# A change to a kernel

A Trainium2 kernel in Tile for eight cores. Each change is traced through the code before it is run; then its result is given, and at the end why.

## The inputs

From the reference program:

~~~python
D_MODEL = 1024
BATCH = 1
SEQ = 512
DEPTH = 1
ML_HEADS = 4
ML_HEAD_DIM = 128
ML_WIDTH = ML_HEADS * ML_HEAD_DIM
ML_CHUNK = 128
CONV_WIDTH = 4
ATT_Q_HEADS = 8
ATT_KV_HEADS = 2
ATT_HEAD_DIM = 64
ATT_WIDTH = ATT_Q_HEADS * ATT_HEAD_DIM
ATT_KV_WIDTH = ATT_KV_HEADS * ATT_HEAD_DIM
WINDOW = 128
ROPE_THETA = 10000.0
D_MIX = ML_WIDTH + ATT_WIDTH
COL_SIZES = (2 * ML_WIDTH, ML_WIDTH, ML_WIDTH, ML_HEADS, ML_HEADS, ATT_WIDTH, ATT_KV_WIDTH, ATT_KV_WIDTH)
SPLIT_POINTS = tuple(sum(COL_SIZES[:i + 1]) for i in range(len(COL_SIZES) - 1))
D_IN_PROJ = sum(COL_SIZES)
N_GROUPS = 4
EXPERTS_PER_GROUP = 8
N_EXPERTS = N_GROUPS * EXPERTS_PER_GROUP
TOP_K_INNER = 2
D_EXPERT = 256
LN_EPS = 1e-5
ALPHA = (2.0 * DEPTH) ** 0.25
BETA = (8.0 * DEPTH) ** -0.25
kernel_name = "hymba_mlstm_swa_hiermoe_deepnorm"
~~~

The reference program's inputs, by name, type and shape, before any split over the cores:

~~~text
x: bfloat16 [1, 512, 1024]
w_in: bfloat16 [1, 1024, 2824]
conv_w: bfloat16 [1, 4, 1024]
conv_b: bfloat16 [1, 1024]
mlstm_gate_bias: bfloat16 [1, 2, 4]
mlstm_norm_w: bfloat16 [1, 512]
attn_sinks: bfloat16 [1, 8]
w_out: bfloat16 [1, 1024, 1024]
ln1_w: bfloat16 [1, 1024]
ln1_b: bfloat16 [1, 1024]
w_group_router: bfloat16 [1, 1024, 4]
b_group_router: bfloat16 [1, 4]
w_expert_router: bfloat16 [1, 1024, 32]
b_expert_router: bfloat16 [1, 32]
w_exp_gate: bfloat16 [1, 32, 1024, 256]
w_exp_up: bfloat16 [1, 32, 1024, 256]
w_exp_down: bfloat16 [1, 32, 256, 1024]
ln2_w: bfloat16 [1, 1024]
ln2_b: bfloat16 [1, 1024]
~~~

## The kernel

This version passes the check below. Parts that the changes do not touch are left out, as marked.

~~~python
import math
import ml_dtypes
import numpy as np
import concourse.bass as bass
from concourse import mybir
from concourse.libnrt import PhysicalAddress
from concourse.replica_groups import get_dma_mask_from_physical, logical_to_physical_core_id
AL = mybir.AluOpType
AF = mybir.ActivationFunctionType
BF = mybir.dt.bfloat16
F32 = mybir.dt.float32
ALPHA = 2.0 ** 0.25
EPS = 1e-5
CAP = 64
GROUPS = [list(range(8))]
def input_shard_spec():
    e = ("core_a", "core_b", "hbm")
    return {
        "w_exp_gate": (None, e, None, None),
        "w_exp_up": (None, e, None, None),
        "w_exp_down": (None, e, None, None),
    }
def _constants():
    ident = np.eye(128, dtype=np.float32)
    rot = np.zeros((128, 128), np.float32)
    for m in range(128):
        if m % 64 < 32:
            rot[m + 32, m] = -1.0
        else:
            rot[m - 32, m] = 1.0
    k, m = np.meshgrid(np.arange(128), np.arange(128), indexing="ij")
# ... lines 32 to 38 left out
    iota = np.tile(np.arange(CAP, dtype=np.float32)[None] + 1, (128, 1))
    tie = np.tile(0.125 * (np.arange(32, dtype=np.float32) % 4)[None], (128, 1))
# ... lines 41 to 51 left out
    for c in range(8):
        ok = band & (64 * c - 128 + j >= 0)
        am[c] = np.tile(np.where(ok, 0.0, -1e9), (2, 1))
# ... lines 55 to 64 left out
def kernel(tc, ins, outs):
# ... lines 66 to 72 left out
    ):
        n_names = [0]
        def T(shape, dt=BF, name=None, tag=None):
            n_names[0] += 1
            tag = tag or name or f"t{n_names[0]}"
            return sb.tile(shape, dt, name=f"{tag}_{n_names[0]}", tag=tag)
        def PS(shape=(128, 512), dt=F32, name=None):
            n_names[0] += 1
            return pp.tile(list(shape), dt, name=name or f"p{n_names[0]}", tag="bank")
        V, S, G, P = nc.vector, nc.scalar, nc.gpsimd, nc.tensor
        fill = T([128, 512], BF, "fill")
# ... lines 84 to 87 left out
        D = nc.sync
        D.dma_start(out=x_sb[:, 0], in_=ins["x"][0, 0:128, :])
        S.dma_start(out=cb[:, 0:128], in_=cb_d[:, 0:128])
        for c in range(1, 4):
            D.dma_start(out=x_sb[:, c], in_=ins["x"][0, 128 * c : 128 * c + 128, :])
        pid = nc.partition_id()
# ... lines 94 to 97 left out
        identf, utri, pairm = (cf[:, 128 * q : 128 * q + 128] for q in range(3))
        tie, quadm = cf[:, 512:544], cf[:, 544:672]
        W = ins["w_in"][0].rearrange("(k p) n -> p k n", p=128)
# ... lines 101 to 108 left out
        G.dma_start(out=gball[:], in_=ins["mlstm_gate_bias"][:, :, :])
# ... lines 110 to 130 left out
        WO = ins["w_out"][0]
# ... lines 132 to 140 left out
        G.dma_start(out=sink[0:64, :], in_=ins["attn_sinks"][0, 0:4].partition_broadcast(64))
        G.dma_start(out=sink[64:128, :], in_=ins["attn_sinks"][0, 4:8].partition_broadcast(64))
# ... lines 143 to 162 left out
        onesf = T([128, 128], F32, "onesf")
# ... lines 164 to 166 left out
        mhalf = T([128, 2], F32, "mhalf")
# ... lines 168 to 174 left out
        fa = T([128, 2, 8, 256], BF, "fa")
        G.memset(fa[:], 0.0)
        epsr = T([1, 3], F32, "epsr")
        V.memset(epsr[:], 0.0)
        V.memset(epsr[:, 1:2], EPS / ALPHA**2)
        S.preload_act_table_set("natural_log_exp_and_others")
        def warm(n, cols=512):
            if n == 0:
                return
            pf = PS()
            for _ in range(n):
                P.matmul(pf[:, 0:cols], lhsT=fill[:, 0:128], rhs=fill[:, 0:cols], start=True, stop=True, skip_group_check=True)
        def fills(bank, n):
            for _ in range(n):
                P.matmul(bank[:, 384:512], lhsT=fill[:, 0:128], rhs=fill[:, 0:128], start=True, stop=True, skip_group_check=True)
# ... lines 190 to 197 left out
        iob = T([128, 2, CAP], BF, "iob")
# ... lines 199 to 249 left out
        G.dma_start(out=wr[:, :, 0:4], in_=ins["w_group_router"][0].rearrange("(k p) n -> p k n", p=128))
        G.dma_start(out=wr[:, :, 4:36], in_=ins["w_expert_router"][0].rearrange("(k p) n -> p k n", p=128))
        G.dma_start(out=brow[:, 0:4], in_=ins["b_group_router"][:, :])
        G.dma_start(out=brow[:, 4:36], in_=ins["b_expert_router"][:, :])
# ... lines 254 to 267 left out
        tk = T([128, 512], F32, "tk")
# ... lines 269 to 278 left out
        LC = math.log(0.25 * 128.0 ** -0.5)
# ... lines 280 to 324 left out
        qkr = T([128, 448], BF, "qkr")
        def rope_mul(out, src, tab):
            t3 = cs[:, tab, 128:192].unsqueeze(1).to_broadcast([128, 4, 64])
            V.tensor_tensor(out[:, 0:256].rearrange("p (q t) -> p q t", t=64), src[:, 0:256].rearrange("p (q t) -> p q t", t=64), t3, AL.mult)
            V.tensor_tensor(out[:, 256:448], src[:, 256:448], cs[:, tab, :], AL.mult)
# ... lines 330 to 337 left out
        tq = T([128, 4, 64], F32, "tq")
# ... lines 339 to 360 left out
        og = T([128, 4, 64], F32, "og")
# ... lines 362 to 419 left out
        lnp = T([128, 2, 512], BF, "lnp")
        lnq = T([128, 2, 256], BF, "lnq")
# ... lines 422 to 455 left out
        with tc.collective(replica_groups=GROUPS, shared_outs=[rcv[:]], sems=1) as cc:
            (sem,) = cc.sems
            inc = cc.remote_dma_broadcast_einops(rcv[:], snd[:], remote_sem=sem, rearrange="R p S f -> S p R f")
            cc.wait_inc(sem, inc, acquire=[rcv[:]])
        ptA = T([128, 4, 128], BF, "ptA")
        ptB = T([64, 4, 128], BF, "ptB")
        V.tensor_copy(ptA[:], pt1[:])
        S.copy(ptB[:], pt2[:])
        py = PS()
# ... lines 465 to 472 left out
        V.tensor_copy(aT[:], po[:])
        def oproj(k, f, first, last):
            for n in range(2):
                P.matmul(
                    py[64 * n : 64 * n + 64, :],
                    lhsT=f,
                    rhs=wout[:, k, 512 * n : 512 * n + 512],
                    start=first,
                    stop=last,
                    skip_group_check=True,
                    tile_position=(0, 64 * n),
                )
        plc = PS((128, 8, 4), BF)
        for k in range(8):
            P.transpose(plc[:, k], lnrow[0:4, 128 * k : 128 * k + 128], ident[0:4, 0:4])
        lnc = T([128, 8, 4], F32, "lnc")
        S.copy(lnc[:], plc[:])
        mT = T([128, 4, 64], BF, "mT")
        rc4 = rcv[:].rearrange("p (h j) t -> p h j t", j=2)
        V.tensor_tensor(mT[:], rc4[:, :, 0, :], rc4[:, :, 1, :], AL.add)
        for q in range(4):
            oproj(q, mT[:, q], False, False)
        for q in range(4):
            oproj(4 + q, aT[:, q], False, q == 3)
        wrs = T([128, 2, 8, 36], F32, "wrs", tag="esb")
        for u in range(2):
            G.tensor_tensor(wrs[:, u], wr[:], lnc[:, :, u : u + 1].to_broadcast([128, 8, 36]), AL.mult)
        wrh = T([128, 2, 8, 36], BF, "wrh", tag="wsb")
        V.tensor_copy(wrh[:, 0], wrs[:, 0])
        V.tensor_tensor(wrh[:, 1], wrs[:, 0], wrh[:, 0], AL.subtract)
        wsum = T([128, 2, 36], F32, "wsum")
        V.reduce_sum(wsum[:], wrs[:].rearrange("p u k n -> p u n k"), mybir.AxisListType.X)
        zb = T([128, 512], BF, "zb", tag="r1")
        S.copy(zb[:], py[:])
        pc = PS((64, 2, 36))
        P.matmul(pc[:], lhsT=onesf[:, 0:64], rhs=wsum[:], start=True, stop=False, skip_group_check=True)
        P.matmul(pc[:, 1], lhsT=ones_r[:, 0:64], rhs=brow[:], start=False, stop=True, skip_group_check=True)
        cwb = T([64, 2, 36], F32, "cwb")
        S.copy(cwb[:], pc[:])
        px = PS((128, 4, 128), BF)
        for t in range(4):
            P.transpose(px[:, t], zb[:, 128 * t : 128 * t + 128], ident)
        zT = T([128, 4, 128], BF, "zT", tag="r2")
        S.copy(zT[:], px[:])
        pl = PS((64, 36))
        L = T([64, 36], F32, "L")
        def project():
            for n in range(2):
                for t in range(4):
                    for u in range(2):
                        P.matmul(
                            pl[:],
                            lhsT=zT[:, t, 64 * n : 64 * n + 64],
                            rhs=wrh[:, u, 4 * n + t, :],
                            start=(n == 0 and t == 0 and u == 0),
                            stop=(n == 1 and t == 3 and u == 1),
                        )
        def logits(mu, rs_):
            t36 = T([64, 36], F32, "t36")
            V.scalar_tensor_tensor(t36[:], cwb[:, 0], mu[0:64, 2:3], pl[:], AL.mult, AL.add)
            V.scalar_tensor_tensor(L[:], t36[:], rs_[0:64], cwb[:, 1], AL.mult, AL.add)
        def layer_norm(psum, mean, w, b, out, fills=(0, 0), eng=V, hook=None):
            cols = out.shape[-1]
            s6 = T([128, 6], F32, "s6")
            V.bn_stats(s6[:], psum)
            m4 = T([128, 4], F32, "m4")
            V.bn_aggr(m4[:, 0:2], s6[:])
            V.scalar_tensor_tensor(m4[:, 1:2], m4[:, 0:1], m4[:, 0:1], m4[:, 1:2], AL.mult, AL.add)
            V.tensor_scalar_mul(m4[:, 2:3], m4[:, 0:1], -1.0)
            warm(fills[0])
            pst = PS((128, 3))
            P.matmul(pst[:], lhsT=onesf[0:1, :], rhs=epsr[:], start=True, stop=False)
            P.matmul(pst[:], lhsT=mean, rhs=m4[:, 0:3], start=False, stop=True)
            warm(fills[1])
            if hook:
                project()
            mu = pst
            v = T([128, 1], F32, "v")
            V.tensor_scalar(v[:], mu[:, 0:1], mu[:, 2:3], mu[:, 1:2], AL.mult, AL.add)
            rs_ = T([128, 1], F32, "rs_")
            G.tensor_tensor(rs_[:], v[:], mhalf[:, 0:1], AL.pow)
            a = T([128, cols], F32, "a", tag="tk" if hook else ("tq" if eng is G else "og"))
            V.scalar_tensor_tensor(a[:], psum, mu[:, 0:1], w, AL.subtract, AL.mult)
            if hook:
                hook(mu, rs_)
            if eng is G:
                S.activation(a[:], a[:], AF.Copy, scale=rs_[:])
                return G.tensor_tensor(out, a[:], b, AL.add)
            return V.scalar_tensor_tensor(out, a[:], rs_[:], b, AL.mult, AL.add)
        x1 = T([128, 512], BF, "x1")
        layer_norm(py[:], pairm, lnp[:, 0], lnp[:, 1], x1[:], (0, 0), hook=logits)
        warm(4)
        xg = T([128, 4, 1024], BF, "xg")
        cg = T([128, 4, 32], BF, "cg")
        with tc.collective(replica_groups=GROUPS, shared_outs=[xg[:], cg[:]], sems=4) as cc:
            parts = ((0, 0, 512), (1, 0, 256), (1, 256, 512))
            xinc = []
            def send_x(n, lo, hi):
                xinc.append(
                    cc.remote_dma_broadcast_einops(
                        xg[:, :, 512 * n + lo : 512 * n + hi],
                        x1[64 * n : 64 * n + 64, lo:hi],
                        remote_sem=cc.sems[len(xinc)],
                        repeat="R (s p) f -> S (R p) s f",
                        sizes={"s": 4},
                    )
                )
# ... lines 580 to 609 left out
            V.tensor_scalar(comb[:], ee[:], es[:], rgs[:], AL.mult, AL.mult)
            cinc = cc.remote_dma_broadcast_einops(cg[:], comb[:], remote_sem=cc.sems[3], repeat="R (s p) f -> S (R p) s f", sizes={"s": 4})
            send_x(*parts[2])
            cc.wait_inc(cc.sems[3], cinc, acquire=[cg[:]])
            for t, (n, lo, hi) in enumerate(parts):
                cc.wait_inc(cc.sems[t], xinc[t], acquire=[xg[:, :, 512 * n + lo : 512 * n + hi]])
        warm(10)
        wc = T([128, 4, 4], BF, "wc")
        V.tensor_copy(wc[:], cg[:, :, bass.ds(pid * 4, 4)])
        msk = T([128, 4, 4], BF, "msk")
        msk_op = V.tensor_single_scalar(msk[:], wc[:], 0.0, AL.is_gt)
        sync = mybir.DependencyInfo(mybir.DependencyClass.Sync, mybir.DependencyReason.DATA)
        for q, (a_, b_) in enumerate(zip(eld, eld[3:])):
            tc.add_manual_dep(b_.ins, a_.ins.name, sync, reason="three loads in flight")
        tc.add_manual_dep(eld[3].ins, snd_op.ins.name, sync, reason="behind the mixer exchange")
        tc.add_manual_dep(eld[7].ins, msk_op.ins.name, sync, reason="behind the router's exchange")
        prk = PS((128, 4, 4))
        P.matmul(prk[:], lhsT=strict, rhs=msk[:], start=True, stop=False, skip_group_check=True)
        for s in range(3):
            P.matmul(
                prk[:, s + 1 : 4],
                lhsT=ones_b,
                rhs=msk[:, s : s + 1, :].to_broadcast([128, 3 - s, 4]),
                start=False,
                stop=(s == 2),
                skip_group_check=True,
            )
        val = T([128, 4, 4], F32, "val")
        valb = T([128, 4, 4], BF, "valb")
        V.scalar_tensor_tensor(valb[:], prk[:], 1.0, msk[:], AL.add, AL.mult)
        V.scalar_tensor_tensor(val[:], prk[:], 1.0, msk[:], AL.add, AL.mult)
        ma = T([128, 4, 32], BF, "ma")
        V.tensor_single_scalar(ma[:], cg[:], 0.0, AL.is_gt)
        pcn = PS((128, 128))
        P.matmul(pcn[:], lhsT=ones_b, rhs=ma[:], start=True, stop=True)
        def gather(sel, xe):
            pg = [PS((128, 2, 256)) for _ in range(4)]
            for b in pg:
                P.matmul(b[:], lhsT=fill[:, 0:128], rhs=fill[:], start=True, stop=False, skip_group_check=True)
            for s, d in [(s, d) for s in range(4) for d in range(6)] + [(s, d) for s in range(4) for d in (6, 7)]:
                P.matmul(pg[d // 2][:, d % 2], lhsT=xg[:, s, 128 * d : 128 * d + 128], rhs=sel[:, s], start=False, stop=(s == 3 and d % 2 == 1), skip_group_check=True)
            for d2 in range(4):
                if d2 % 2 == 0:
                    V.tensor_copy(xe[:, 2 * d2 : 2 * d2 + 2], pg[d2][:])
                else:
                    S.copy(xe[:, 2 * d2 : 2 * d2 + 2], pg[d2][:])
        def slot_select():
            sel = T([128, 4, 4, CAP], BF, "sel", tag="mrow")
            for s in range(4):
                V.tensor_tensor(
                    sel[:, s],
                    iob[:, 0:1].to_broadcast([128, 4, CAP]),
                    valb[:, s].unsqueeze(2).to_broadcast([128, 4, CAP]),
                    AL.is_equal,
                )
            return sel
        def slot_transpose(sel):
            selT = T([128, 2, 512], BF, "selT", tag="zrow")
            for st in range(2):
                pst = PS((128, 512), BF)
                for s in range(4):
                    P.transpose(pst[:, 128 * s : 128 * s + 128], sel[:, s, 2 * st : 2 * st + 2, :], ident)
                if st == 0:
                    V.tensor_copy(selT[:, st], pst[:])
                else:
                    S.copy(selT[:, st], pst[:])
            pw = PS((128, 2, 2))
            for st in range(2):
                for s in range(4):
                    P.matmul(pw[:, st], lhsT=sel[:, s, 2 * st : 2 * st + 2, :], rhs=wc[:, s, 2 * st : 2 * st + 2], start=(s == 0), stop=(s == 3), skip_group_check=True)
            wsl = T([128, 2], F32, "wsl")
            for u in range(2):
                V.tensor_scalar_mul(wsl[64 * u : 64 * u + 64, :], pw[64 * u : 64 * u + 64, :, u], 0.5 / ALPHA)
            return selT, wsl
        def gate_up(blocks, tag):
            nb = len(blocks)
            hT = T([128, nb, 2, CAP], BF, "hT" + tag)
            pgu = PS((128, 2, nb, 2, CAP))
            for u, (bg, bu, bx) in enumerate(blocks):
                for gu, w_ in ((0, bg), (1, bu)):
                    for ft in range(2):
                        for k in range(8):
                            P.matmul(
                                pgu[:, gu, u, ft],
                                lhsT=w_[:, k, 128 * ft : 128 * ft + 128],
                                rhs=bx[:, k],
                                start=(k == 0),
                                stop=(k == 7),
                                skip_group_check=True,
                            )
            th = T([128, nb, 2, CAP], F32, "th" + tag)
            S.activation(th[:], pgu[:, 0], AF.Tanh, scale=0.5)
            V.scalar_tensor_tensor(th[:], th[:], 1.0, pgu[:, 0], AL.add, AL.mult)
            V.tensor_tensor(hT[:], th[:], pgu[:, 1], AL.mult)
            return hT
        def expert_pair(xe, st):
            es_ = (2 * st, 2 * st + 1)
            return gate_up([(wg[:, e], wu[:, e], xe[:, :, 64 * e : 64 * e + 64]) for e in es_], str(st))
        def down_pair(hT, wsl, osb, st):
            for n in range(2):
                pd = PS()
                for ft in range(2):
                    for u in range(2):
                        P.matmul(
                            pd[64 * u : 64 * u + 64, :],
                            lhsT=hT[:, u, ft, :],
                            rhs=wd[:, 2 * st + u, ft, 512 * n : 512 * n + 512],
                            start=(ft == 0),
                            stop=(ft == 1),
                            skip_group_check=True,
                            tile_position=(0, 64 * u),
                        )
                if n == 0:
                    V.tensor_scalar_mul(osb[:, st, 0:512], pd[:], wsl[:, st : st + 1])
                else:
                    S.activation(osb[:, st, 512:1024], pd[:], AF.Copy, scale=wsl[:, st : st + 1])
        def scatter(selT, osb, n, s):
            pyy = PS()
            for st in range(2):
                P.matmul(
                    pyy[:],
                    lhsT=selT[:, st, 128 * s : 128 * s + 128],
                    rhs=osb[:, st, 512 * n : 512 * n + 512],
                    start=(st == 0),
                    stop=(st == 1),
                    skip_group_check=True,
                )
            return pyy
        sel = slot_select()
        xe = T([128, 8, 256], BF, "xe")
        gather(sel, xe)
        cnt = T([128, 32], F32, "cnt")
        V.reduce_sum(cnt[:], pcn[:].rearrange("p (s e) -> p e s", e=32), mybir.AxisListType.X)
        cnt2 = T([128, 32], F32, "cnt2")
        V.tensor_tensor(cnt2[:], cnt[:], tie, AL.add)
        cmx = T([128, 8], F32, "cmx")
        V.reduce_max(cmx[:], cnt2[:].rearrange("p (c e) -> p c e", e=4), mybir.AxisListType.X)
        oha = T([128, 8, 4], F32, "oha")
        V.tensor_tensor(oha[:], cnt2[:].rearrange("p (c e) -> p c e", e=4), cmx[:].unsqueeze(2).to_broadcast([128, 8, 4]), AL.is_ge)
        oh = T([128, 4], F32, "oh")
        V.tensor_copy(oh[:], oha[:, bass.ds(pid, 1), :].squeeze(1))
        ohi = T([1, 4], F32, "ohi")
        V.scalar_tensor_tensor(ohi[:], tie[0:1, 0:4], 8.0, oh[0:1, :], AL.mult, AL.mult)
# ... lines 753 to 755 left out
        ev = nc.values_load(eidx[0:1, 0:1], engines=[mybir.EngineType.SP], min_val=0, max_val=3)
        wg5 = T([128, 8, 256], BF, "wg5", tag="xT")
        wu5 = T([128, 8, 256], BF, "wu5", tag="xq")
        wd5 = T([128, 2, 1024], BF, "wd5")
        for t_, nm in ((wg5, "w_exp_gate"), (wu5, "w_exp_up"), (wd5, "w_exp_down")):
            D.dma_start(out=t_[:], in_=ins[nm][0, bass.ds(ev, 1)].rearrange("e (k p) n -> p (e k) n", p=128))
        ohb = oh[:].unsqueeze(1).to_broadcast([128, 4, 4])
        vo = T([128, 4, 4], F32, "vo")
        val5 = T([128, 4], BF, "val5")
        V.tensor_tensor(vo[:], val[:], ohb, AL.mult)
        with nc.allow_low_precision("one nonzero term"):
            V.reduce_sum(val5[:], vo[:], mybir.AxisListType.X)
        sel5 = T([128, 4, 2, CAP], BF, "sel5")
        for u in range(2):
            V.tensor_tensor(
                sel5[:, :, u],
                iob[:, 1:2].to_broadcast([128, 4, CAP]),
                val5[:].unsqueeze(2).to_broadcast([128, 4, CAP]),
                AL.is_equal,
            )
        wo5 = T([128, 4, 4], BF, "wo5")
        wc5 = T([128, 4], BF, "wc5")
        V.tensor_tensor(wo5[:], wc[:], ohb, AL.mult)
        with nc.allow_low_precision("one nonzero term"):
            V.reduce_sum(wc5[:], wo5[:], mybir.AxisListType.X)
        rem = T([1, 32], F32, "rem")
        V.scalar_tensor_tensor(rem[:], oha[0:1].rearrange("p c e -> p (c e)"), -float(CAP), cnt[0:1, :], AL.mult, AL.add)
        rmx = T([1, 1], F32, "rmx")
        V.reduce_max(rmx[:], rem[:], mybir.AxisListType.X)
        stp = T([1, 8], F32, "stp")
        V.tensor_scalar(stp[:], cf[0:1, 384:392], -1.0, float(CAP), AL.add, AL.mult)
        V.tensor_single_scalar(stp[:], stp[:], rmx[:], AL.is_lt)
        nblk = T([1, 1], mybir.dt.int32, "nblk")
        with nc.allow_low_precision("small exact integer"):
            V.reduce_sum(nblk[:], stp[:], mybir.AxisListType.X)
        nr = nc.values_load(nblk[0:1, 0:1], min_val=0, max_val=8)
        xe5 = T([128, 8, CAP], BF, "xe5")
        pg5 = PS((128, 8, CAP))
        for d in range(8):
            for s in range(4):
                P.matmul(pg5[:, d], lhsT=xg[:, s, 128 * d : 128 * d + 128], rhs=sel5[:, s, 0], start=(s == 0), stop=(s == 3), skip_group_check=True)
        S.copy(xe5[:], pg5[:])
        hT0 = expert_pair(xe, 0)
        selT, wsl = slot_transpose(sel)
        hT1 = expert_pair(xe, 1)
        pw5 = PS((128, 1))
        for s in range(4):
            P.matmul(pw5[:], lhsT=sel5[:, s], rhs=wc5[:, s : s + 1], start=(s == 0), stop=(s == 3))
        wsl5 = T([128, 1], F32, "wsl5")
        V.tensor_scalar_mul(wsl5[:], pw5[:], 0.5 / ALPHA)
        osb = T([128, 2, 1024], BF, "osb")
        down_pair(hT0, wsl, osb, 0)
        hT5 = gate_up([(wg5, wu5, xe5)], "5")
        down_pair(hT1, wsl, osb, 1)
        selT5 = T([128, 512], BF, "selT5")
        pst5 = PS((128, 512), BF)
        for s in range(4):
            P.transpose(pst5[:, 128 * s : 128 * s + 128], sel5[:, s], ident)
        S.copy(selT5[:], pst5[:])
        pd5 = PS()
        for ft in range(2):
            for n in range(2):
                P.matmul(
                    pd5[64 * n : 64 * n + 64, :],
                    lhsT=hT5[:, 0, ft, :],
                    rhs=wd5[:, ft, 512 * n : 512 * n + 512],
                    start=(ft == 0),
                    stop=(ft == 1),
                    skip_group_check=True,
                    tile_position=(0, 64 * n),
                )
        osb5 = T([128, 512], BF, "osb5")
        V.tensor_scalar_mul(osb5[:], pd5[:], wsl5[:])
        ys = T([128, 4, 1024], BF, "ys", tag="x_sb")
        yr = T([128, 4, 1024], BF, "yr", tag="wA")
        for s in range(4):
            pyy = [PS(), PS()]
            for st in range(2):
                for n in range(2):
                    P.matmul(
                        pyy[n][:],
                        lhsT=selT[:, st, 128 * s : 128 * s + 128],
                        rhs=osb[:, st, 512 * n : 512 * n + 512],
                        start=(st == 0),
                        stop=False,
                        skip_group_check=True,
                    )
            for n in range(2):
                r = slice(64 * n, 64 * n + 64)
                P.matmul(pyy[n][:], lhsT=selT5[r, 128 * s : 128 * s + 128], rhs=osb5[r, :], start=False, stop=True, skip_group_check=True, tile_position=(64 * n, 0))
            V.tensor_copy(ys[:, s, 0:512], pyy[0][:])
            S.copy(ys[:, s, 512:1024], pyy[1][:])
        def fold_norm(h, partials, out):
            z = PS((128, 256))
            for q in range(4):
                P.matmul(
                    z[32 * q : 32 * q + 32, :],
                    lhsT=ident[:, 64 * (q // 2) + 32 * h : 64 * (q // 2) + 32 * h + 32],
                    rhs=x1[:, 256 * (q % 2) : 256 * (q % 2) + 256],
                    start=True,
                    stop=False,
                    skip_group_check=True,
                    tile_position=(0, 32 * q),
                )
            for part in partials:
                for s in (2 * h, 2 * h + 1):
                    for q in range(4):
                        P.matmul(
                            z[32 * q : 32 * q + 32, :],
                            lhsT=fold[:, s, 32 * h : 32 * h + 32],
                            rhs=part[:, s, 256 * q : 256 * q + 256],
                            start=False,
                            stop=(s % 2 == 1 and part is partials[-1]),
                            skip_group_check=True,
                            tile_position=(0, 32 * q),
                        )
            layer_norm(z[:], quadm, lnq[:, 0], lnq[:, 1], out, eng=(G if h == 0 else V))
        def to_rank0(cc, sem, buf):
            inc = 0
            for arm in tc.SwitchCoreId([mybir.EngineType.Pool], n=128):
                base = arm.logical - arm.logical % 8
                phys = [logical_to_physical_core_id(base + r, arm.node_id_4) for r in range(8)]
                masks = [get_dma_mask_from_physical(phys[r], phys[0]) for r in range(8)]
                r = arm.logical % 8
                if r == 0:
                    cc.wait_inc(sem, sum(bin(m).count("1") for m in masks[1:]), acquire=[buf])
                else:
                    to = PhysicalAddress.from_phys(phys[0])
                    cc.remote_dma(
                        buf[:, r], buf[:, 0], remote_sem=sem, pid=to.pnc, routing_id=to.rid, dma_engine_mask=masks[r]
                    )
        def store(h, buf):
            o = outs[0][0].rearrange("(r h p) (q f) -> h q p r f", r=8, h=2, q=4)[h]
            for q in range(4):
                (D if q % 2 == 0 else S).dma_start(out=o[q], in_=buf[32 * q : 32 * q + 32])
        with tc.collective(replica_groups=GROUPS, shared_outs=[yr[:], fa[:]], sems=5) as cc:
            incs = []
            pieces = (slice(0, 2), slice(2, 3), slice(3, 4))
            for t, hs in enumerate(pieces):
                incs.append(
                    cc.remote_dma_broadcast_einops(
                        yr[:, hs], ys[:, hs], remote_sem=cc.sems[t], rearrange="R (S p) s f -> S (R p) s f", sizes={"S": 8}
                    )
                )
            for h in range(2):
                for t in ((0,), (1, 2))[h]:
                    cc.wait_inc(cc.sems[t], incs[t], acquire=[yr[:, pieces[t]]])
                fold_norm(h, [yr], fa[:, h, 0])
                to_rank0(cc, cc.sems[3 + h], fa[:, h])
        for h in range(2):
            store(h, fa[:, h])
        with tc.If(nr > 1):
            extra = T([128, 2, 4, 1024], BF, "extra", tag="wout")
            ysx, yrx = extra[:, 0], extra[:, 1]
            V.memset(ysx, 0.0)
            V.scalar_tensor_tensor(val[:], ohb, -float(CAP), val[:], AL.mult, AL.add)
            with tc.For_i(1, nr):
                V.tensor_scalar_add(val[:], val[:], -float(CAP))
                V.tensor_copy(valb[:], val[:])
                sel = slot_select()
                gather(sel, xe)
                selT, wsl = slot_transpose(sel)
                for st in range(2):
                    hT = expert_pair(xe, st)
                    down_pair(hT, wsl, osb, st)
                for n in range(2):
                    for s in range(4):
                        pyy = scatter(selT, osb, n, s)
                        V.tensor_tensor(ysx[:, s, 512 * n : 512 * n + 512], ysx[:, s, 512 * n : 512 * n + 512], pyy[:], AL.add)
            with tc.collective(replica_groups=GROUPS, shared_outs=[yrx], sems=1) as cc:
                (sem,) = cc.sems
                inc = cc.remote_dma_broadcast_einops(yrx, ysx, remote_sem=sem, rearrange="R (S p) s f -> S (R p) s f", sizes={"S": 8})
                cc.wait_inc(sem, inc, acquire=[yrx])
            with tc.collective(replica_groups=GROUPS, shared_outs=[fa[:]], sems=2) as cc:
                for h in range(2):
                    fin = T([128, 256], BF, f"fin{h}")
                    fold_norm(h, [yr, yrx], fin[:])
                    inc = cc.remote_dma_broadcast_einops(fa[:, h], fin[:], remote_sem=cc.sems[h], repeat="R p f -> S p R f")
                    cc.wait_inc(cc.sems[h], inc, acquire=[fa[:, h]])
            for h in range(2):
                store(h, fa[:, h])
~~~

## The check

Each version is built for the chip and then run in the instruction-level simulator with its race detector on. The run must end, and the outputs must be finite and agree with the reference within bounds. A version can fail by a data race, a semaphore race, a deadlock, NaN or inf, wrong values, a read of memory that it has not written, or a refusal by the build. The simulator fills memory that was never written with NaN and refuses most reads of bytes that still belong to an earlier tile. Tile gives a tile its slot at its first write; tiles of one tag take their slots in the order in which the code first writes them, while other ready work may be reordered; a deadlock over slots is found when the kernel is built. The race detector takes semaphore waits and drains, with what follows from them, as order. Queue order serves between TensorE's matmuls and transposes, except in the row-tile case below; on another engine it does not order a compute instruction's write after an earlier compute instruction's read, whatever the distance. It also counts as data races, when nothing orders them, two engines on one PSUM bank and 32-partition quadrant, reads included; two matmuls from different row tiles of one tiling mode into one bank and quadrant; and two Pool instructions in which different Q7 cores both read or both write the same 16 partitions, the cores being counted from each operand's start partition. A wait on an engine's compute instruction covers its earlier compute instructions. Most reads of SBUF or PSUM bytes last written under another tensor's name are refused, padding included.

## Change 1, to the kernel above

~~~diff
--- before.py
+++ after.py
@@ -12,6 +12,7 @@
 ALPHA = 2.0 ** 0.25
 EPS = 1e-5
 CAP = 64
+EXT = 32
 GROUPS = [list(range(8))]
 def input_shard_spec():
     e = ("core_a", "core_b", "hbm")
@@ -494,6 +495,27 @@
             oproj(q, mT[:, q], False, False)
         for q in range(4):
             oproj(4 + q, aT[:, q], False, q == 3)
+        def norm_stats(psum):
+            s6 = T([128, 6], F32, "s6")
+            V.bn_stats(s6[:], psum)
+            m4 = T([128, 4], F32, "m4")
+            V.bn_aggr(m4[:, 0:2], s6[:])
+            V.scalar_tensor_tensor(m4[:, 1:2], m4[:, 0:1], m4[:, 0:1], m4[:, 1:2], AL.mult, AL.add)
+            V.tensor_scalar_mul(m4[:, 2:3], m4[:, 0:1], -1.0)
+            return m4
+        def norm_scale(psum, m4, mean, w, tag):
+            mu = PS((128, 3))
+            P.matmul(mu[:], lhsT=onesf[0:1, :], rhs=epsr[:], start=True, stop=False)
+            P.matmul(mu[:], lhsT=mean, rhs=m4[:, 0:3], start=False, stop=True)
+            v = T([128, 1], F32, "v")
+            V.tensor_scalar(v[:], mu[:, 0:1], mu[:, 2:3], mu[:, 1:2], AL.mult, AL.add)
+            rs_ = T([128, 1], F32, "rs_")
+            G.tensor_tensor(rs_[:], v[:], mhalf[:, 0:1], AL.pow)
+            a = T([128, w.shape[-1]], F32, "a", tag=tag)
+            V.scalar_tensor_tensor(a[:], psum, mu[:, 0:1], w, AL.subtract, AL.mult)
+            return mu, rs_, a
+        def norm_apply(scaled, b, out):
+            return V.scalar_tensor_tensor(out, scaled[2][:], scaled[1][:], b, AL.mult, AL.add)
         wrs = T([128, 2, 8, 36], F32, "wrs", tag="esb")
         for u in range(2):
             G.tensor_tensor(wrs[:, u], wr[:], lnc[:, :, u : u + 1].to_broadcast([128, 8, 36]), AL.mult)
@@ -502,6 +524,7 @@
         V.tensor_tensor(wrh[:, 1], wrs[:, 0], wrh[:, 0], AL.subtract)
         wsum = T([128, 2, 36], F32, "wsum")
         V.reduce_sum(wsum[:], wrs[:].rearrange("p u k n -> p u n k"), mybir.AxisListType.X)
+        m4 = norm_stats(py[:])
         zb = T([128, 512], BF, "zb", tag="r1")
         S.copy(zb[:], py[:])
         pc = PS((64, 2, 36))
@@ -509,6 +532,8 @@
         P.matmul(pc[:, 1], lhsT=ones_r[:, 0:64], rhs=brow[:], start=False, stop=True, skip_group_check=True)
         cwb = T([64, 2, 36], F32, "cwb")
         S.copy(cwb[:], pc[:])
+        x1 = T([128, 512], BF, "x1")
+        sc = norm_scale(py[:], m4, pairm, lnp[:, 0], "tk")
         px = PS((128, 4, 128), BF)
         for t in range(4):
             P.transpose(px[:, t], zb[:, 128 * t : 128 * t + 128], ident)
@@ -516,51 +541,20 @@
         S.copy(zT[:], px[:])
         pl = PS((64, 36))
         L = T([64, 36], F32, "L")
-        def project():
-            for n in range(2):
-                for t in range(4):
-                    for u in range(2):
-                        P.matmul(
-                            pl[:],
-                            lhsT=zT[:, t, 64 * n : 64 * n + 64],
-                            rhs=wrh[:, u, 4 * n + t, :],
-                            start=(n == 0 and t == 0 and u == 0),
-                            stop=(n == 1 and t == 3 and u == 1),
-                        )
-        def logits(mu, rs_):
-            t36 = T([64, 36], F32, "t36")
-            V.scalar_tensor_tensor(t36[:], cwb[:, 0], mu[0:64, 2:3], pl[:], AL.mult, AL.add)
-            V.scalar_tensor_tensor(L[:], t36[:], rs_[0:64], cwb[:, 1], AL.mult, AL.add)
-        def layer_norm(psum, mean, w, b, out, fills=(0, 0), eng=V, hook=None):
-            cols = out.shape[-1]
-            s6 = T([128, 6], F32, "s6")
-            V.bn_stats(s6[:], psum)
-            m4 = T([128, 4], F32, "m4")
-            V.bn_aggr(m4[:, 0:2], s6[:])
-            V.scalar_tensor_tensor(m4[:, 1:2], m4[:, 0:1], m4[:, 0:1], m4[:, 1:2], AL.mult, AL.add)
-            V.tensor_scalar_mul(m4[:, 2:3], m4[:, 0:1], -1.0)
-            warm(fills[0])
-            pst = PS((128, 3))
-            P.matmul(pst[:], lhsT=onesf[0:1, :], rhs=epsr[:], start=True, stop=False)
-            P.matmul(pst[:], lhsT=mean, rhs=m4[:, 0:3], start=False, stop=True)
-            warm(fills[1])
-            if hook:
-                project()
-            mu = pst
-            v = T([128, 1], F32, "v")
-            V.tensor_scalar(v[:], mu[:, 0:1], mu[:, 2:3], mu[:, 1:2], AL.mult, AL.add)
-            rs_ = T([128, 1], F32, "rs_")
-            G.tensor_tensor(rs_[:], v[:], mhalf[:, 0:1], AL.pow)
-            a = T([128, cols], F32, "a", tag="tk" if hook else ("tq" if eng is G else "og"))
-            V.scalar_tensor_tensor(a[:], psum, mu[:, 0:1], w, AL.subtract, AL.mult)
-            if hook:
-                hook(mu, rs_)
-            if eng is G:
-                S.activation(a[:], a[:], AF.Copy, scale=rs_[:])
-                return G.tensor_tensor(out, a[:], b, AL.add)
-            return V.scalar_tensor_tensor(out, a[:], rs_[:], b, AL.mult, AL.add)
-        x1 = T([128, 512], BF, "x1")
-        layer_norm(py[:], pairm, lnp[:, 0], lnp[:, 1], x1[:], (0, 0), hook=logits)
+        for n in range(2):
+            for t in range(4):
+                for u in range(2):
+                    P.matmul(
+                        pl[:],
+                        lhsT=zT[:, t, 64 * n : 64 * n + 64],
+                        rhs=wrh[:, u, 4 * n + t, :],
+                        start=(n == 0 and t == 0 and u == 0),
+                        stop=(n == 1 and t == 3 and u == 1),
+                    )
+        norm_apply(sc, lnp[:, 1], x1[:])
+        t36 = T([64, 36], F32, "t36")
+        V.scalar_tensor_tensor(t36[:], cwb[:, 0], sc[0][0:64, 2:3], pl[:], AL.mult, AL.add)
+        V.scalar_tensor_tensor(L[:], t36[:], sc[1][0:64], cwb[:, 1], AL.mult, AL.add)
         warm(4)
         xg = T([128, 4, 1024], BF, "xg")
         cg = T([128, 4, 32], BF, "cg")
@@ -614,15 +608,19 @@
             for t, (n, lo, hi) in enumerate(parts):
                 cc.wait_inc(cc.sems[t], xinc[t], acquire=[xg[:, :, 512 * n + lo : 512 * n + hi]])
         warm(10)
-        wc = T([128, 4, 4], BF, "wc")
-        V.tensor_copy(wc[:], cg[:, :, bass.ds(pid * 4, 4)])
         msk = T([128, 4, 4], BF, "msk")
-        msk_op = V.tensor_single_scalar(msk[:], wc[:], 0.0, AL.is_gt)
+        msk_op = V.tensor_single_scalar(msk[:], cg[:, :, bass.ds(pid * 4, 4)], 0.0, AL.is_gt)
         sync = mybir.DependencyInfo(mybir.DependencyClass.Sync, mybir.DependencyReason.DATA)
         for q, (a_, b_) in enumerate(zip(eld, eld[3:])):
             tc.add_manual_dep(b_.ins, a_.ins.name, sync, reason="three loads in flight")
         tc.add_manual_dep(eld[3].ins, snd_op.ins.name, sync, reason="behind the mixer exchange")
         tc.add_manual_dep(eld[7].ins, msk_op.ins.name, sync, reason="behind the router's exchange")
+        def gather_banks():
+            pg = [PS((128, 2, 256)) for _ in range(4)]
+            for b in pg:
+                P.matmul(b[:], lhsT=fill[:, 0:128], rhs=fill[:], start=True, stop=False, skip_group_check=True)
+            return pg
+        banks = gather_banks()
         prk = PS((128, 4, 4))
         P.matmul(prk[:], lhsT=strict, rhs=msk[:], start=True, stop=False, skip_group_check=True)
         for s in range(3):
@@ -634,6 +632,8 @@
                 stop=(s == 2),
                 skip_group_check=True,
             )
+        wc = T([128, 4, 4], BF, "wc")
+        V.tensor_copy(wc[:], cg[:, :, bass.ds(pid * 4, 4)])
         val = T([128, 4, 4], F32, "val")
         valb = T([128, 4, 4], BF, "valb")
         V.scalar_tensor_tensor(valb[:], prk[:], 1.0, msk[:], AL.add, AL.mult)
@@ -642,10 +642,7 @@
         V.tensor_single_scalar(ma[:], cg[:], 0.0, AL.is_gt)
         pcn = PS((128, 128))
         P.matmul(pcn[:], lhsT=ones_b, rhs=ma[:], start=True, stop=True)
-        def gather(sel, xe):
-            pg = [PS((128, 2, 256)) for _ in range(4)]
-            for b in pg:
-                P.matmul(b[:], lhsT=fill[:, 0:128], rhs=fill[:], start=True, stop=False, skip_group_check=True)
+        def gather(sel, xe, pg):
             for s, d in [(s, d) for s in range(4) for d in range(6)] + [(s, d) for s in range(4) for d in (6, 7)]:
                 P.matmul(pg[d // 2][:, d % 2], lhsT=xg[:, s, 128 * d : 128 * d + 128], rhs=sel[:, s], start=False, stop=(s == 3 and d % 2 == 1), skip_group_check=True)
             for d2 in range(4):
@@ -681,10 +678,10 @@
             for u in range(2):
                 V.tensor_scalar_mul(wsl[64 * u : 64 * u + 64, :], pw[64 * u : 64 * u + 64, :, u], 0.5 / ALPHA)
             return selT, wsl
-        def gate_up(blocks, tag):
+        def gate_up(blocks, tag, w=CAP):
             nb = len(blocks)
-            hT = T([128, nb, 2, CAP], BF, "hT" + tag)
-            pgu = PS((128, 2, nb, 2, CAP))
+            hT = T([128, nb, 2, w], BF, "hT" + tag)
+            pgu = PS((128, 2, nb, 2, w))
             for u, (bg, bu, bx) in enumerate(blocks):
                 for gu, w_ in ((0, bg), (1, bu)):
                     for ft in range(2):
@@ -697,7 +694,7 @@
                                 stop=(k == 7),
                                 skip_group_check=True,
                             )
-            th = T([128, nb, 2, CAP], F32, "th" + tag)
+            th = T([128, nb, 2, w], F32, "th" + tag)
             S.activation(th[:], pgu[:, 0], AF.Tanh, scale=0.5)
             V.scalar_tensor_tensor(th[:], th[:], 1.0, pgu[:, 0], AL.add, AL.mult)
             V.tensor_tensor(hT[:], th[:], pgu[:, 1], AL.mult)
@@ -737,7 +734,7 @@
             return pyy
         sel = slot_select()
         xe = T([128, 8, 256], BF, "xe")
-        gather(sel, xe)
+        gather(sel, xe, banks)
         cnt = T([128, 32], F32, "cnt")
         V.reduce_sum(cnt[:], pcn[:].rearrange("p (s e) -> p e s", e=32), mybir.AxisListType.X)
         cnt2 = T([128, 32], F32, "cnt2")
@@ -765,12 +762,12 @@
         V.tensor_tensor(vo[:], val[:], ohb, AL.mult)
         with nc.allow_low_precision("one nonzero term"):
             V.reduce_sum(val5[:], vo[:], mybir.AxisListType.X)
-        sel5 = T([128, 4, 2, CAP], BF, "sel5")
-        for u in range(2):
+        sel5 = T([128, 4, 4, EXT], BF, "sel5")
+        for u in range(4):
             V.tensor_tensor(
                 sel5[:, :, u],
-                iob[:, 1:2].to_broadcast([128, 4, CAP]),
-                val5[:].unsqueeze(2).to_broadcast([128, 4, CAP]),
+                iob[:, 1:2, 0:EXT].to_broadcast([128, 4, EXT]),
+                val5[:].unsqueeze(2).to_broadcast([128, 4, EXT]),
                 AL.is_equal,
             )
         wo5 = T([128, 4, 4], BF, "wo5")
@@ -779,7 +776,7 @@
         with nc.allow_low_precision("one nonzero term"):
             V.reduce_sum(wc5[:], wo5[:], mybir.AxisListType.X)
         rem = T([1, 32], F32, "rem")
-        V.scalar_tensor_tensor(rem[:], oha[0:1].rearrange("p c e -> p (c e)"), -float(CAP), cnt[0:1, :], AL.mult, AL.add)
+        V.scalar_tensor_tensor(rem[:], oha[0:1].rearrange("p c e -> p (c e)"), -float(EXT), cnt[0:1, :], AL.mult, AL.add)
         rmx = T([1, 1], F32, "rmx")
         V.reduce_max(rmx[:], rem[:], mybir.AxisListType.X)
         stp = T([1, 8], F32, "stp")
@@ -789,8 +786,8 @@
         with nc.allow_low_precision("small exact integer"):
             V.reduce_sum(nblk[:], stp[:], mybir.AxisListType.X)
         nr = nc.values_load(nblk[0:1, 0:1], min_val=0, max_val=8)
-        xe5 = T([128, 8, CAP], BF, "xe5")
-        pg5 = PS((128, 8, CAP))
+        xe5 = T([128, 8, EXT], BF, "xe5")
+        pg5 = PS((128, 8, EXT))
         for d in range(8):
             for s in range(4):
                 P.matmul(pg5[:, d], lhsT=xg[:, s, 128 * d : 128 * d + 128], rhs=sel5[:, s, 0], start=(s == 0), stop=(s == 3), skip_group_check=True)
@@ -805,26 +802,26 @@
         V.tensor_scalar_mul(wsl5[:], pw5[:], 0.5 / ALPHA)
         osb = T([128, 2, 1024], BF, "osb")
         down_pair(hT0, wsl, osb, 0)
-        hT5 = gate_up([(wg5, wu5, xe5)], "5")
+        hT5 = gate_up([(wg5, wu5, xe5)], "5", EXT)
         down_pair(hT1, wsl, osb, 1)
         selT5 = T([128, 512], BF, "selT5")
         pst5 = PS((128, 512), BF)
         for s in range(4):
             P.transpose(pst5[:, 128 * s : 128 * s + 128], sel5[:, s], ident)
         S.copy(selT5[:], pst5[:])
-        pd5 = PS()
+        pd5 = PS((128, 256))
         for ft in range(2):
-            for n in range(2):
+            for q in range(4):
                 P.matmul(
-                    pd5[64 * n : 64 * n + 64, :],
+                    pd5[32 * q : 32 * q + 32, :],
                     lhsT=hT5[:, 0, ft, :],
-                    rhs=wd5[:, ft, 512 * n : 512 * n + 512],
+                    rhs=wd5[:, ft, 256 * q : 256 * q + 256],
                     start=(ft == 0),
                     stop=(ft == 1),
                     skip_group_check=True,
-                    tile_position=(0, 64 * n),
+                    tile_position=(0, 32 * q),
                 )
-        osb5 = T([128, 512], BF, "osb5")
+        osb5 = T([128, 256], BF, "osb5")
         V.tensor_scalar_mul(osb5[:], pd5[:], wsl5[:])
         ys = T([128, 4, 1024], BF, "ys", tag="x_sb")
         yr = T([128, 4, 1024], BF, "yr", tag="wA")
@@ -840,12 +837,20 @@
                         stop=False,
                         skip_group_check=True,
                     )
-            for n in range(2):
-                r = slice(64 * n, 64 * n + 64)
-                P.matmul(pyy[n][:], lhsT=selT5[r, 128 * s : 128 * s + 128], rhs=osb5[r, :], start=False, stop=True, skip_group_check=True, tile_position=(64 * n, 0))
+            for q in range(4):
+                r = slice(32 * q, 32 * q + 32)
+                P.matmul(
+                    pyy[q // 2][:, 256 * (q % 2) : 256 * (q % 2) + 256],
+                    lhsT=selT5[r, 128 * s : 128 * s + 128],
+                    rhs=osb5[r, :],
+                    start=False,
+                    stop=(q % 2 == 1),
+                    skip_group_check=True,
+                    tile_position=(32 * q, 0),
+                )
             V.tensor_copy(ys[:, s, 0:512], pyy[0][:])
             S.copy(ys[:, s, 512:1024], pyy[1][:])
-        def fold_norm(h, partials, out):
+        def fold_half(h, partials):
             z = PS((128, 256))
             for q in range(4):
                 P.matmul(
@@ -869,7 +874,7 @@
                             skip_group_check=True,
                             tile_position=(0, 32 * q),
                         )
-            layer_norm(z[:], quadm, lnq[:, 0], lnq[:, 1], out, eng=(G if h == 0 else V))
+            return z
         def to_rank0(cc, sem, buf):
             inc = 0
             for arm in tc.SwitchCoreId([mybir.EngineType.Pool], n=128):
@@ -888,32 +893,40 @@
             o = outs[0][0].rearrange("(r h p) (q f) -> h q p r f", r=8, h=2, q=4)[h]
             for q in range(4):
                 (D if q % 2 == 0 else S).dma_start(out=o[q], in_=buf[32 * q : 32 * q + 32])
-        with tc.collective(replica_groups=GROUPS, shared_outs=[yr[:], fa[:]], sems=5) as cc:
+        with tc.collective(replica_groups=GROUPS, shared_outs=[yr[:], fa[:]], sems=6) as cc:
             incs = []
-            pieces = (slice(0, 2), slice(2, 3), slice(3, 4))
-            for t, hs in enumerate(pieces):
+            for t in range(4):
                 incs.append(
                     cc.remote_dma_broadcast_einops(
-                        yr[:, hs], ys[:, hs], remote_sem=cc.sems[t], rearrange="R (S p) s f -> S (R p) s f", sizes={"S": 8}
+                        yr[:, t : t + 1], ys[:, t : t + 1], remote_sem=cc.sems[t], rearrange="R (S p) s f -> S (R p) s f", sizes={"S": 8}
                     )
                 )
-            for h in range(2):
-                for t in ((0,), (1, 2))[h]:
-                    cc.wait_inc(cc.sems[t], incs[t], acquire=[yr[:, pieces[t]]])
-                fold_norm(h, [yr], fa[:, h, 0])
-                to_rank0(cc, cc.sems[3 + h], fa[:, h])
+            def arrived(h):
+                for t in (2 * h, 2 * h + 1):
+                    cc.wait_inc(cc.sems[t], incs[t], acquire=[yr[:, t : t + 1]])
+            arrived(0)
+            z0 = fold_half(0, [yr])
+            sc0 = norm_scale(z0[:], norm_stats(z0[:]), quadm, lnq[:, 0], "tq")
+            arrived(1)
+            z1 = fold_half(1, [yr])
+            m1 = norm_stats(z1[:])
+            norm_apply(sc0, lnq[:, 1], fa[:, 0, 0])
+            to_rank0(cc, cc.sems[4], fa[:, 0])
+            sc1 = norm_scale(z1[:], m1, quadm, lnq[:, 0], "og")
+            norm_apply(sc1, lnq[:, 1], fa[:, 1, 0])
+            to_rank0(cc, cc.sems[5], fa[:, 1])
         for h in range(2):
             store(h, fa[:, h])
         with tc.If(nr > 1):
             extra = T([128, 2, 4, 1024], BF, "extra", tag="wout")
             ysx, yrx = extra[:, 0], extra[:, 1]
             V.memset(ysx, 0.0)
-            V.scalar_tensor_tensor(val[:], ohb, -float(CAP), val[:], AL.mult, AL.add)
+            V.scalar_tensor_tensor(val[:], ohb, -float(EXT), val[:], AL.mult, AL.add)
             with tc.For_i(1, nr):
                 V.tensor_scalar_add(val[:], val[:], -float(CAP))
                 V.tensor_copy(valb[:], val[:])
                 sel = slot_select()
-                gather(sel, xe)
+                gather(sel, xe, gather_banks())
                 selT, wsl = slot_transpose(sel)
                 for st in range(2):
                     hT = expert_pair(xe, st)
@@ -929,7 +942,8 @@
             with tc.collective(replica_groups=GROUPS, shared_outs=[fa[:]], sems=2) as cc:
                 for h in range(2):
                     fin = T([128, 256], BF, f"fin{h}")
-                    fold_norm(h, [yr, yrx], fin[:])
+                    z = fold_half(h, [yr, yrx])
+                    norm_apply(norm_scale(z[:], norm_stats(z[:]), quadm, lnq[:, 0], "tq"), lnq[:, 1], fin[:])
                     inc = cc.remote_dma_broadcast_einops(fa[:, h], fin[:], remote_sem=cc.sems[h], repeat="R p f -> S p R f")
                     cc.wait_inc(cc.sems[h], inc, acquire=[fa[:, h]])
             for h in range(2):
~~~

### Trace

1. Hunks, in order.
 - `EXT = 32`: a constant.
 - `norm_stats`, `norm_scale`, `norm_apply`: `layer_norm` split in three; SBUF tags `s6`, `m4`, `v`, `rs_`, a passed tag for `a`; one bank for `mu`.
 - Router block: stats moved before `zb`, scale before `px`, projection inlined.
 - `msk` reads `cg` directly; `wc` is written later.
 - `gather_banks`: four banks filled before `prk`.
 - `gate_up` gets width `w`.
 - `sel5` [128,4,4,32], `rem` with EXT, `xe5` and `pg5` 32 wide.
 - `pd5` [128,256] by four column tiles; `osb5` [128,256].
 - Scatter of the extra expert: four matmuls by row tiles, two per `pyy` bank.
 - Final exchange: six semaphores, pieces of one `s`, norms interleaved.
 - Overflow branch: `-float(EXT)`, new helper calls.

2. First norm. Does anything read before a write? `norm_stats(py[:])` follows both `oproj` loops, so `py` is complete in tracked order. `m4` columns 0:2 come from `bn_aggr`, column 2 from `tensor_scalar_mul`; the matmul reads `m4[:, 0:3]`. `epsr` and `onesf` belong to earlier code. `S.copy(zb[:], py[:])` shares the bank with `bn_stats`; Tile orders same-bank accesses of two engines. `t36` takes one PSUM tensor, `pl`, and `mu` as a pointer scalar, which the Trainium skill's PSUM page does not count among the tensor inputs. Legal, with writers ahead of readers.

3. Banks there: live together are `py`, `pc`, `mu`, `px`, `pl`, five. `mu` is written before `px` and last read by `t36`, whose other inputs are `cwb` and `pl`. None of those needs a bank that `mu` blocks unless the pool has fewer than six or so; the pool line is left out, but each later `gather` already opened four banks with `pcn` alive. No cycle appears in the printed lines.

4. `msk` and `wc`. `cg` is acquired by `cc.wait_inc(cc.sems[3], cinc, acquire=[cg[:]])` before either. `wc` is next read in `valb`'s successors, `slot_transpose` and `wo5`, all after its new place. `eld[7]` still hangs on `msk_op`. This closes at the new `V.tensor_copy(wc[:], ...)`.

5. `gather_banks`. Four banks hold the fill; then `prk` and `pcn` take two more, six in all. Could a start in `prk` clear bits of `pg`? Each `PS` tile is padded to a bank, so no. The gather's matmuls keep `start=False` and add where the fill matmul set the bits, over all 512 columns and 128 partitions. `pcn` is released by `cnt`, which does not wait for the gather. In the loop the helper's fill matmuls, with `start=True`, run on each trip.

6. Slot arithmetic. The value row `iob[:, 1:2, 0:EXT]` is [128,1,32], broadcast to [128,4,32] for the four `s`. The contents of `iob` are left out; the old code used the same row for the second 64 slots, so the first 32 of it stand for slots 65 to 96. With count 100: `rem` is 100 - 32 = 68, above 64, so `stp` has two ones (0 and 64) and `nr` = 2, one loop trip. Before the loop `val` is lowered by 32 and in the trip by 64, so slots 97 to 100 become 1 to 4; slots 65 to 96 become -31 to 0 and match nothing. With count 96, `rem` = 64 is not below, one block, no trip. Counting is consistent.

7. Extra expert's shapes. `sel5[:, s]` is 4 × 32 = 128 columns, so `pw5` [128,1] and each transpose into `pst5` are full, giving four copies of 32 slots over the partitions. `pg5` is 8 × 32 × 4 = 1024 bytes, `pgu` 512 bytes. `pd5`: q = 0 writes partitions 0–31 at tile (0,0), q = 1 partitions 32–63 at (0,32), q = 3 partitions 96–127 at (0,96). Each is a different quadrant, and the skill's PSUM page calls groups in different quadrants independent, so q = 1's start does not clear q = 0's bits. `wsl5` repeats the weight in each copy. Correct.

8. Scatter of `osb5`. Does the order between its matmuls hold? For s = 0 the first four matmuls use 128 rows. Then
 - q = 0: rows 0–31, `tile_position=(0, 0)`, output `pyy[0][:, 0:256]`;
 - q = 1: rows 32–63, `tile_position=(32, 0)`, output `pyy[0][:, 256:512]`;
 - q = 2: rows 64–95, (64, 0), `pyy[1][:, 0:256]`;
 - q = 3: rows 96–127, (96, 0), `pyy[1][:, 256:512]`.

 Each output covers all 128 partitions, hence four quadrants. q = 0 and q = 1 are both 32-row tiles of the same mode, adjacent in issue, into one bank and the same quadrants. Disjoint columns do not help: the Trainium skill's PSUM page says that different row tiles may not access one bank at the same time and that software must order them, with a collision measured on the chip.

9. Is there a line that orders them? Neither reads the other's output, no other engine's instruction lies between them, and no manual dependency is added. Tile gives these two TensorE instructions queue order only, which the check accepts except across row tiles of one mode in one bank and quadrant. The replaced code put rows 0–63 into `pyy[0]` and rows 64–127 into `pyy[1]`, one row tile per bank; that separation is gone. `V.tensor_copy(ys[:, s, 0:512], pyy[0][:])` waits only after both. The pairs (0,1) and (2,3) repeat for s = 1, 2, 3: eight unordered pairs, on every schedule.

10. Remaining places. Six semaphores: 0 to 3 for the pieces, 4 and 5 for `to_rank0`, with waits of `incs[t]` on matching indices. `arrived(1)` precedes `norm_apply(sc0)`, but all four sends precede both, so no core waits for a later send. `sc1`'s `rs_` is first written after `norm_apply(sc0)` in code order, so a one-slot tag does not cycle; `a` uses `tq` and `og`. In the overflow branch each half's scale is applied before the next half begins. `fa[:, h, 0]` is written before `to_rank0`.

11. Weighing. The new norms, banks and slot counts hold up on the printed lines. The certain fault is the scatter: two row tiles of one mode into one PSUM bank and quadrant, with no semaphore between them. It lies before the final exchange and on the unconditional path. The race detector is expected to report this as a PSUM conflict between matmuls.

Verdict before the run: it fails with a data race (chance of passing: 4 in 100).

### Result

The version failed with a data race.

~~~text
concourse.bass_interp.WorkerRaceCondition: Worker process crashed during simulation: 1 (exit code 1), 2 (exit code 1), 3 (exit code 1), 4 (exit code 1), 5 (exit code 1), 6 (exit code 1), 7 (exit code 1), 8 (exit code 1)
Worker 1 raised bass_rust.PsumBankConflict: PSUM bank conflict (core 0): PE WRITE(p222_1253) and the earlier PE WRITE(p222_1253) both use PSUM bank 7, partitions 0-31, and nothing orders them: the earlier instruction is PE instruction #1255 and engine PE is only synchronized with PE instructions through #1245. PSUM collision: two Tensor Engine matmuls from different row tiles (stationary operands at SBUF partitions 0 and 32, tiling mode 32x128) write the same PSUM bank quadrant (partitions 0-127 and 0-127) without ordering. The PE array runs different row tiles of one tiling mode concurrently; [cut]
Prior Instruction I-1259 :  PE Matmult wait:S[DVE_88]>=141 out=[dt.float32@p222_1253_set:[[512, 128], [1, 256]]] in=[dt.bfloat16@osb5_219_1249_set:[[256, 32], [1, 256]], dt.bfloat16@selT5_216_1233_set:[[512, 32], [1, 128]]] start_tensor_calc=False stop_tensor_calc=False tile_size=(32, 128) tile_position=(0, 0) ldweights=False  layer=timed_kernel
Current Instruction I-1260 :  PE Matmult out=[dt.float32@p222_1253_set+256:[[512, 128], [1, 256]]] in=[dt.bfloat16@osb5_219_1249_set+8192:[[256, 32], [1, 256]], dt.bfloat16@selT5_216_1233_set+16384:[[512, 32], [1, 128]]] start_tensor_calc=False stop_tensor_calc=True tile_size=(32, 128) tile_position=(32, 0) ldweights=False  update:S[PE_88]+=6 layer=timed_kernel
Prior Instruction Traceback:
File "kernel.py", line 842, in kernel
P.matmul(
~~~

## Trying a fix

Steps 8 and 9 found it. Instructions I-1259 and I-1260 are the s = 0 scatter matmuls q = 0 and q = 1, at tiles (0, 0) and (32, 0), both writing p222 in bank 7. The fix tried here is one 64-row tile per bank; the message's tail is cut.

~~~diff
--- before.py
+++ after.py
@@ -822,6 +822,9 @@
                     tile_position=(0, 32 * q),
                 )
-        osb5 = T([128, 256], BF, "osb5")
-        V.tensor_scalar_mul(osb5[:], pd5[:], wsl5[:])
+        osb5 = T([128, 512], BF, "osb5")
+        V.memset(osb5[:], 0.0)
+        for q in range(4):
+            r = slice(32 * q, 32 * q + 32)
+            V.tensor_scalar_mul(osb5[r, 256 * (q % 2) : 256 * (q % 2) + 256], pd5[r, :], wsl5[r, :])
         ys = T([128, 4, 1024], BF, "ys", tag="x_sb")
         yr = T([128, 4, 1024], BF, "yr", tag="wA")
@@ -838,15 +841,7 @@
                         skip_group_check=True,
                     )
-            for q in range(4):
-                r = slice(32 * q, 32 * q + 32)
-                P.matmul(
-                    pyy[q // 2][:, 256 * (q % 2) : 256 * (q % 2) + 256],
-                    lhsT=selT5[r, 128 * s : 128 * s + 128],
-                    rhs=osb5[r, :],
-                    start=False,
-                    stop=(q % 2 == 1),
-                    skip_group_check=True,
-                    tile_position=(32 * q, 0),
-                )
+            for n in range(2):
+                r = slice(64 * n, 64 * n + 64)
+                P.matmul(pyy[n][:], lhsT=selT5[r, 128 * s : 128 * s + 128], rhs=osb5[r, :], start=False, stop=True, skip_group_check=True, tile_position=(64 * n, 0))
             V.tensor_copy(ys[:, s, 0:512], pyy[0][:])
             S.copy(ys[:, s, 512:1024], pyy[1][:])
~~~

Each pyy bank again receives one 64-row tile. Its two 32-slot copies meet complementary column halves of osb5, and the memset makes the other halves zero, so each output column gets one copy's contribution. osb5 returns to its earlier 1024 bytes per partition, and no bank is added. The extra Vector writes are tracked by Tile. The main risk is a fault in the final exchange or overflow branch, hidden until now; the trace finds none there. Chance of passing: 87 in 100.

The patched version passed the check.

The run passes with the patch, which was not run on a chip. It cures the fault: each `pyy` bank again takes one 64-row tile. It gives up the change's 32-row scatter tiles and 256-column `osb5`; half of the entries in `osb5` are zeros, and one Vector write becomes a memset and four. The narrower slots, `pd5`, the norms and the exchange stay, none tested alone. One row tile per bank is this patch's way and not a need: two row tiles may share a bank and quadrant where a semaphore orders them.

## Why change 1 failed

The deciding rule stands in the Trainium skill's PSUM page and in the message: row tiles of one tiling mode run concurrently, and software must order two that write one bank and quadrant. Disjoint columns do not matter.

The code before the change sent rows 0–63 to `pyy[0]` and rows 64–127 to `pyy[1]`, so each bank had one row tile.

The fault is not one of the simulator alone: that page reports error 1004 from 4 fp32 columns per matmul upward, and each matmul here writes 256 (not run on a chip).

The trace in hindsight. The verdict before the run was right. Step 8 decided it, by writing out rows, `tile_position` and bank for each `q`; step 9 closed off an ordering, and its eight pairs recount as two pairs for each of four `s`. Step 3 miscounts without effect: `pl` is first written from `zT`, the copy of `px`, so those two banks are never live together and at most four of its five are; and only the first `gather`, not each one, opened its four banks with `pcn` alive, since `cnt` reads `pcn` last. Step 6 rests on left-out contents of `iob` and of `cf[0:1, 384:392]`, and step 3 on the left-out bank count; the patched version keeps those lines, and its passing run shows that they pass this check. No printed line shows whether `nr > 1` held in that run, so it need not have exercised the overflow branch.

To carry over. When a change splits a matmul's contraction into more row tiles by `tile_position`, list each tile's start row with its output bank and quadrants: two row tiles of one mode may not share a bank and quadrant unordered, even at disjoint columns.
